# A change to a kernel

A Trainium2 kernel in Tile. Each change is traced through the code before it is run; then its result is given, and at the end why.

## The inputs

From the reference program:

~~~python
D_MODEL = 1024
BATCH = 1
SEQ = 512
DEPTH = 1
HEAD_DIM = 64
NSA_HEADS = 8
NSA_KV_HEADS = 2
SWA_HEADS = 8
SWA_KV_HEADS = 2
N_HEADS = NSA_HEADS + SWA_HEADS
MIX_WIDTH = N_HEADS * HEAD_DIM
CMP_LEN = 32
CMP_STRIDE = 16
CMP_HIDDEN = 128
SEL_LEN = 64
N_SEL = 16
NSA_WINDOW = 512
NSA_Q_BLOCK = 64
SWA_WINDOW = 128
SWA_Q_BLOCK = 128
D_FF = 2816
CONV_W = 3
PLE_DIM = 256
RMS_EPS = 1e-6
NEG_INF = -1e30
FORCE_BONUS = 1e6
NSA_Q_W = NSA_HEADS * HEAD_DIM
NSA_KV_W = NSA_KV_HEADS * HEAD_DIM
NSA_GATE_W = 3 * NSA_HEADS
SWA_Q_W = SWA_HEADS * HEAD_DIM
SWA_KV_W = SWA_KV_HEADS * HEAD_DIM
IN_SPLITS = [NSA_Q_W] + [NSA_KV_W] * 6 + [NSA_GATE_W, SWA_Q_W, SWA_KV_W, SWA_KV_W]
IN_WIDTH = sum(IN_SPLITS)
IN_SPLIT_POINTS = [int(v) for v in np.cumsum(IN_SPLITS)[:-1]]
kernel_name = 'hybrid_nsa_swa_sink_convffn_block'
_drawn_inputs = setup_inputs
def setup_inputs(seed: int = 0) -> dict:
    key = jax.random.key(seed)
    ks = jax.random.split(key, 24)
    f32 = jnp.float32
    L = DEPTH
    def nrm(k, shape, scale):
        return jax.random.normal(k, shape, f32) * scale
    def gain(k):
        return 1.0 + 0.02 * jax.random.normal(k, (L, D_MODEL), f32)
    return {
        'x': nrm(ks[0], (BATCH, SEQ, D_MODEL), 1.0),
        'p': nrm(ks[1], (DEPTH, BATCH, SEQ, PLE_DIM), 1.0),
        'attn_pre_g': gain(ks[2]),
        'w_in': nrm(ks[3], (L, D_MODEL, IN_WIDTH), D_MODEL ** -0.5),
        'cmp_pe_k': nrm(ks[4], (L, CMP_LEN, HEAD_DIM), 0.02),
        'cmp_w1_k': nrm(ks[5], (L, CMP_LEN * HEAD_DIM, CMP_HIDDEN), (CMP_LEN * HEAD_DIM) ** -0.5),
        'cmp_w2_k': nrm(ks[6], (L, CMP_HIDDEN, HEAD_DIM), CMP_HIDDEN ** -0.5),
        'cmp_pe_v': nrm(ks[7], (L, CMP_LEN, HEAD_DIM), 0.02),
        'cmp_w1_v': nrm(ks[8], (L, CMP_LEN * HEAD_DIM, CMP_HIDDEN), (CMP_LEN * HEAD_DIM) ** -0.5),
        'cmp_w2_v': nrm(ks[9], (L, CMP_HIDDEN, HEAD_DIM), CMP_HIDDEN ** -0.5),
        'sinks': nrm(ks[10], (L, SWA_HEADS), 1.0),
        'w_o': nrm(ks[11], (L, MIX_WIDTH, D_MODEL), MIX_WIDTH ** -0.5),
        'attn_post_g': gain(ks[12]),
        'mlp_pre_g': gain(ks[13]),
        'w_gate_up': nrm(ks[14], (L, D_MODEL, 2 * D_FF), D_MODEL ** -0.5),
        'conv_w': nrm(ks[15], (L, CONV_W, D_FF), CONV_W ** -0.5),
        'conv_b': nrm(ks[16], (L, D_FF), 0.01),
        'w_down': nrm(ks[17], (L, D_FF, D_MODEL), D_FF ** -0.5),
        'mlp_post_g': gain(ks[18]),
        'w_ple': nrm(ks[19], (L, PLE_DIM, D_MODEL), PLE_DIM ** -0.5),
        'w_ple_gate': nrm(ks[20], (L, D_MODEL, D_MODEL), D_MODEL ** -0.5),
    }
def setup_inputs(seed=0):
    import zlib
    import numpy as np
    out = dict(_drawn_inputs(seed))
    spreads = {}
    factors = {'cmp_pe_k': 8.0,
     'cmp_pe_v': 6.058,
     'attn_post_g': 3.629,
     'mlp_pre_g': 3.42,
     'conv_b': 23.411,
     'mlp_post_g': 18.652}
    for name, (base, spread) in spreads.items():
        noise = np.random.default_rng([zlib.crc32(name.encode()), seed]).standard_normal(out[name].shape)
        drawn = base * np.exp(spread * noise) if base else spread * noise
        out[name] = __import__('jax').numpy.asarray(drawn.astype(out[name].dtype))
    for name, factor in factors.items():
        out[name] = (out[name] * factor).astype(out[name].dtype)
    return out
~~~

## The kernel

This version passes the check below. Parts that the changes do not touch are left out, as marked.

~~~python
from bisect import insort
from contextlib import contextmanager
import numpy as np
import concourse.bass as bass
import concourse.tile as tile
from concourse import mybir
F32 = mybir.dt.float32
F32R = mybir.dt.float32r
I32 = mybir.dt.int32
AF = mybir.ActivationFunctionType
ALU = mybir.AluOpType
P = 128
T = 512
D = 1024
KC = D // P
NFF = 22
NQT = T // P
HD = 64
NCMP = 32
EPS = 1e-6
BIG = 1e34
SLOPES = [float(np.float32(2.0 ** (-(h + 1) / 2.0))) for h in range(16)]
C_GPRE, C_GPOST, C_GMLP, C_GMPOST = 0, 8, 16, 24
C_CW = 32
C_CB = C_CW + 3 * NFF
C_SINK = C_CB + NFF
C_PEK = C_SINK + 8
C_PEV = C_PEK + 16
NCOL = C_PEV + 16
URGENT = -100000
FILL = 100000
LATE = 200000
SLOTS = {"u": 26, "kn": 4, "p": 6, "pt": 3, "tt": 2, "wh": 6}
BANK = [dict(C="mm", D="mm", U="t", V="t"), dict(C="s", D="o", U="s", V="s"), dict(U="mm", V="mm", C="t", D="t", C1="s", D1="o")]
TTAG = ["p"] * 4 + ["kn", "tt", "pt"] + ["u"] * 5
# ... lines 36 to 43 stand in the diff
HALF = [slice(h * H, (h + 1) * H) for h in range(2)]
TCARGS = dict(schedule_with_timeline_sim=True)
WARM = 9
EARLY = 5
PAIRS = 2
THIRD = (NCMP + 2 * T) // 3
UNITS = 3
SHIFT = {("l", 4): 0.88, ("pe2", 2): -4.0, ("v", 4): 1.95, ("oe", 3): -1.52, ("e", 3): 1.52, ("s", 4): -0.33,
         ("pm", 2): 1.91, ("pn", 2): -0.47, ("g", 4): 1.14, ("oh", 2): 0.97, ("fe", 3): 0.12, ("rc", 3): -1.18,
         ("gc", 2): 1.04, ("m", 4): 0.11, ("n", 4): -2.1}
ORDER = [(k, g, qt) for k in "ns" for g in range(2) for qt in (3, 0, 2, 1)]
PLE_PS = ["mm", "s", "mm", "s", "mm", "s", "o", "s"]
ETAG = ["pt", "u", "u", "u"]
LATE_PS = ["mm", "s", "mm", "s", "s", "mm", "s", "s"]
CYC = ["s", "o", "t", "t", "s", "mm", "s", "mm"]
class Plan:
    LAG = 0.17
    LAGPE = 0.33
    def __init__(self, rooms):
        self.rooms = rooms
        self.ops = {}
        self.users = {}
        self.busy = {p: [] for p in rooms}
    def held(self, room, token):
        self.users[token] = set()
        self.busy[room].append(token)
    def add(self, name, eng, us, rank, f, after=(), take=(), use=(), land=0.0, beside=None):
        assert name not in self.ops, name
        if rank < 100:
            rank += SHIFT.get((name[0], len(name)), 0.0)
        self.ops[name] = (eng, us, rank, f, [a for a in after if a], list(take), land, beside)
        for _, token in take:
# ... lines 76 to 78 left out
    def order(self, free):
# ... lines 80 to 82 left out
        for t, u in self.users.items():
            for n in u:
                uses.setdefault(n, []).append(t)
        for name, op in ops.items():
            after = set(op[4])
            left[name], since[name] = len(after), 0.0
            for a in after:
                assert a in ops, (name, a)
                then.setdefault(a, []).append(name)
        rank = lambda n: ops[n][2]
        for name in sorted(ops, key=rank):
            if not left[name]:
                todo.setdefault(ops[name][0], []).append(name)
        never = 1e9
        def ready(name):
            t, take = since[name], ops[name][5]
            for room in {r for r, _ in take}:
                k = sum(r == room for r, _ in take)
# ... lines 101 to 105 left out
        while len(out) < len(ops):
# ... lines 107 to 128 left out
            out.append((t, name))
# ... lines 130 to 143 left out
    def emit(self, **free):
        for _, name in self.order(free):
            self.ops[name][3]()
class Block:
    def __init__(self, tc, io, ctx):
# ... lines 149 to 155 left out
        self.rp = en(tc.tile_pool(name="rb", bufs=2))
        self.sp = en(tc.tile_pool(name="s", bufs=4))
        self.tp = en(tc.tile_pool(name="tiny", bufs=2))
        self.dp = en(tc.tile_pool(name="away", bufs=1, space=bass.MemoryType.DRAM))
        self.pp = en(tc.tile_pool(name="ps", bufs=1, space=bass.MemoryType.PSUM))
        self.n = 0
        self.ordered = False
# ... lines 163 to 168 left out
        keep = tc.cur_priority
# ... lines 170 to 173 left out
    def nm(self, s):
        self.n += 1
        return f"{self.phase}_{s}_{self.n}"
    def u(self, shape, dtype=F32, tag="u"):
        return self.up.tile(shape, dtype, tag=tag, name=self.nm("u"), bufs=SLOTS[tag])
# ... lines 179 to 186 left out
    def weight(self, src, n=1024, hi_by="act", lo="dve", tag="wh", early=False, keep=False):
# ... lines 188 to 190 left out
        hi, lw = (self.up.tile([P, n], F32R, tag=t, name=self.nm("wh"), bufs=SLOTS[t]) for t in tags)
        if hi_by == "act":
            h = nc.scalar.activation(hi, raw, AF.Copy)
# ... lines 194 to 197 left out
        if keep:
            self.tc.keep_in_program_order(h)
            self.tc.keep_in_program_order(l)
# ... lines 201 to 205 left out
    def mm3(self, ps, wt, off, x, start, stop, keep=False):
# ... lines 207 to 210 left out
        if keep or self.ordered:
            self.tc.keep_in_program_order(r)
# ... lines 213 to 219 left out
    def gemm(self, *a, **k):
        for _ in self.gemm_steps(*a, **k):
# ... lines 222 to 226 left out
    def rstd_col(self, acc, cname, tag="t"):
# ... lines 228 to 230 left out
        for tb in range(n):
            r = nc.tensor.matmul(ps[:, tb : tb + 1], acc[:, tb * P : (tb + 1) * P], self.ones, start=True, stop=True)
            if tb == 0:
                self.tc.keep_in_program_order(r)
        v = self.tiny([P, n], "rv")
        nc.vector.tensor_scalar(v, ps[:, 0:n], 1.0 / D, EPS, op0=ALU.mult, op1=ALU.add)
# ... lines 237 to 239 left out
    def rstd_row(self, y, cname, copy=True, tag="t"):
        nc = self.nc
        pb = self.ps(tag)
        for tb in range(y.shape[1]):
            r = nc.tensor.transpose(pb[:, tb * P : (tb + 1) * P], y[:, tb : tb + 1].broadcast_to([P, P]), self.ident)
            if tb == 0:
                self.tc.keep_in_program_order(r)
# ... lines 247 to 259 left out
    def load_late(self, dst, src):
        self.tc.keep_in_program_order(self.nc.sync.dma_start(dst, src))
# ... lines 262 to 280 left out
    def col(self, i):
        return self.cols[:, i : i + 1]
    def bias_tables(self):
# ... lines 284 to 306 left out
        nc.vector.tensor_scalar(self.nsink, self.cols[:, C_SINK : C_SINK + 8], -1.0, None, op0=ALU.mult)
# ... lines 308 to 311 left out
    def load_x(self):
# ... lines 313 to 317 left out
        keep = self.tc.keep_in_program_order
        raws = []
        for c in range(KC):
# ... lines 321 to 326 left out
            raws.append((xt, wr))
# ... lines 328 to 334 left out
        for c, (xt, wr) in enumerate(raws):
            g = self.u([P, 2, T], F32R)
            hi, lo = (self.u([P, 408], F32R, "wh") for _ in range(2))
            if c == 0:
                squares(0)
                keep(nc.vector.tensor_scalar(g[:, 0, :], xt, self.col(C_GPRE), None, op0=ALU.mult))
                keep(nc.vector.tensor_copy(hi, wr))
            else:
                keep(nc.scalar.activation(g[:, 0, :], xt, AF.Copy, scale=self.col(C_GPRE + c)))
                keep(nc.scalar.activation(hi, wr, AF.Copy))
            keep(nc.vector.tensor_sub(lo, wr, hi.bitcast(F32)))
            keep(nc.vector.scalar_tensor_tensor(g[:, 1, :], xt, self.col(C_GPRE + c), g[:, 0, :].bitcast(F32),
                                                op0=ALU.mult, op1=ALU.subtract))
            self.wv.append((hi, lo))
            self.xg.append(g)
# ... lines 350 to 353 left out
    def v_natural(self):
# ... lines 355 to 358 left out
        for c in range(KC):
            x = self.xg[c]
            hi, lo = self.wv[c]
            for tb in range(NQT):
                ts = slice(tb * P, (tb + 1) * P)
                o = pv[tb][:, :NV]
# ... lines 365 to 370 left out
        for tb in range(NQT):
            v = self.s([P, T])
            nc.scalar.activation(v[:, :NV], pv[tb][:, :NV], AF.Copy, scale=self.r1c[:, tb : tb + 1])
# ... lines 374 to 377 left out
            self.vs.append(vt)
# ... lines 379 to 381 left out
            nc.vector.reciprocal(self.gate[:, tb, :], e)
    def proj_weight(self, f, lo="dve"):
        return self.weight(self.io["win"][f], lo=lo)
    def proj(self, wt, f=None):
# ... lines 386 to 391 left out
        else:
            nc.vector.scalar_tensor_tensor(v, ps, self.qscale[:, f : f + 1], self.r1b, op0=ALU.mult, op1=ALU.mult)
        t = self.u([P, 2, T], F32R, "tt")
        nc.scalar.activation(t[:, 0, :], v, AF.Copy)
# ... lines 396 to 413 left out
    def compress_in(self, w, c_pe):
# ... lines 415 to 434 left out
        nc.scalar.activation(hi, xf, AF.Copy)
        nc.vector.tensor_sub(lo, xf, hi.bitcast(F32))
        return hi, lo
    def compress(self, hi, lo, w1):
# ... lines 439 to 443 left out
        for half in range(2):
            w1t = self.weight(w1[half], early=True)
            for cc in range(4):
                c = half * 4 + cc
                wh, wl = (w[:, cc * 256 : cc * 256 + 256] for w in w1t)
                nc.tensor.matmul(o, hi[:, c, :], wh, start=c == 0, stop=False)
                nc.tensor.matmul(o, hi[:, c, :], wl, start=False, stop=False)
                nc.tensor.matmul(o, lo[:, c, :], wh, start=False, stop=c == KC - 1)
        rs = self.s([P, 256])
        nc.scalar.activation(rs[:NX], o, AF.Copy)
        return rs
    def compress_hidden(self, rs):
# ... lines 456 to 459 left out
        self.tc.keep_in_program_order(nc.tensor.transpose(pt[:, 0:NX], rs[:NX, 0:128], self.ident[:NX, :NX]))
        nc.tensor.transpose(pt[:, 128 : 128 + NX], rs[:NX, 128:256], self.ident[:NX, :NX])
        ab = self.s([P, 2, NX])
        nc.scalar.activation(ab, pt[:, 0:256].rearrange("p (a n) -> p a n", a=2)[:, :, :NX], AF.Copy)
# ... lines 464 to 470 left out
    def first_q(self, f):
        self.phase = "projq"
        self.ordered = True
        for _ in self.proj_q(self.proj_weight(f), f):
            pass
        self.ordered = False
    def compress_out(self, hk, hv):
# ... lines 478 to 487 left out
        self.tc.keep_in_program_order(nc.tensor.matmul(o, w2[:, 0:128], gk, start=True, stop=True))
        for g in range(2):
            nc.tensor.matmul(pk[0:31, 128 + 64 * g : 192 + 64 * g], gv[:, g, :], w2[:, 128:192], start=True, stop=True)
        for g in range(2):
# ... lines 492 to 495 left out
            nc.vector.tensor_scalar(hi, o[:, g, :], 1.0, None, op0=ALU.mult)
# ... lines 497 to 502 left out
        for i in range(1, 4):
            nc.scalar.activation(self.vc[32 * i : 32 * i + 31], self.vc[0:31].bitcast(F32), AF.Copy)
# ... lines 505 to 507 left out
    def scale_rows(self, ap, col, gate=1.0):
        self.tc.keep_in_program_order(self.nc.gpsimd.tensor_scalar(ap, ap, col, gate, op0=ALU.mult, op1=ALU.mult))
    def score(self, o, lhs, kh, kl):
        keep = self.tc.keep_in_program_order
        keep(self.nc.tensor.matmul(o, lhs, kh, start=True, stop=False))
        keep(self.nc.tensor.matmul(o, lhs, kl, start=False, stop=True))
    def soft(self, dst, src, bias, slope, first, out):
        self.tc.keep_in_program_order(self.nc.vector.tensor_tensor_reduce(
            dst, src, bias, op0=ALU.add, op1=ALU.min, scale=slope, scalar=first, accum_out=out))
    def exp(self, p, nm, sm):
        self.tc.keep_in_program_order(self.nc.scalar.activation(p, p, AF.Exp, bias=nm, scale=-1.0, accum_out=sm))
    def plan_units(self, plan, qready):
        nc, a = self.nc, plan.add
        keep = self.tc.keep_in_program_order
# ... lines 522 to 526 left out
        group = [[] for _ in range(4)]
        for i, (kind, g, qt) in enumerate(units):
# ... lines 529 to 678 left out
            for j, (b, kb) in enumerate(blocks):
# ... lines 680 to 696 left out
                def high(j=j, u=u):
                    t = u["t", j] = self.u([P, 2, T], F32R, "pt")
                    keep(nc.scalar.activation(t[:, 0, :], u["pt", j], AF.Copy))
# ... lines 700 to 711 left out
                def high_c(r, j=j, u=u, i=i, place=place):
                    t = self.pair[i % PAIRS]
                    keep(nc.scalar.activation(place(r, False, t), u["pt", j][32 * r : 32 * r + 32, :P], AF.Copy))
# ... lines 715 to 727 left out
                if b < 2:
                    op(("h", i, j), "ACT", 0.475, y, high, [("t", i, j)], [("P", ("P", i, j))], [("pt", i, j)])
# ... lines 730 to 742 left out
            def out_up(u=u):
                u["up"] = self.s([P, T], F32, "as")
                keep(nc.scalar.activation(u["up"][0:64, :], u["po"][64:128, :], AF.Copy))
# ... lines 746 to 751 left out
            def out_high(u=u, k=k, qt=qt):
                if self.mixt[k] is None:
                    self.mixt[k] = [self.u([P, 2, T], F32R) for _ in range(2)]
                keep(nc.scalar.activation(self.mixt[k][0][:, :, qt * P : (qt + 1) * P], u["of"], AF.Copy))
# ... lines 756 to 766 left out
            group[k].append(i)
# ... lines 768 to 771 left out
    def plan_projections(self, plan, order, due, given):
        nc, io, a = self.nc, self.io, plan.add
        keep = self.tc.keep_in_program_order
        ready = {}
        for n, f in enumerate(order):
# ... lines 777 to 781 left out
            def high(z=z):
                z["w"] = [self.u([P, D], F32R, "wh") for _ in range(2)]
                keep(nc.scalar.activation(z["w"][0], z["raw"], AF.Copy))
# ... lines 785 to 791 left out
            def finish(part, f=f, z=z):
                self.phase = "fill"
                if part == 0:
                    z["v"] = self.s([P, T])
                    if f == 8:
                        keep(nc.vector.tensor_mul(z["v"], z["ps"], self.r1b))
                    else:
                        keep(nc.vector.scalar_tensor_tensor(z["v"], z["ps"], self.qscale[:, f : f + 1], self.r1b,
                                                            op0=ALU.mult, op1=ALU.mult))
                elif part == 1:
                    z["t"] = self.u([P, 2, T], F32R, "tt")
                    keep(nc.scalar.activation(z["t"][:, 0, :], z["v"], AF.Copy))
                else:
                    keep(nc.gpsimd.tensor_sub(z["t"][:, 1, :], z["v"], z["t"][:, 0, :].bitcast(F32)))
# ... lines 806 to 818 left out
            if f in given:
                for t in ("wh", "wl"):
                    plan.held("wh", (t, f))
            else:
                a(("w", f), "SP", 1.5, rank - 100, load, (), [("wr", ("raw", f))], land=2.0)
                a(("wh", f), "ACT", 0.95, 0.9 * n - 1.5, high, [("w", f)], [("wh", ("wh", f)), ("wh", ("wl", f))], [("raw", f)])
                a(("wl", f), "POOL", 2.35, 0.9 * n - 1.3, low, [("wh", f)], (), [("raw", f)])
            for c in range(KC):
                last = c == KC - 1
                a(("f", f, c), "PE", 3 * 0.227, rank + c, lambda c=c, step=step: step(c), [("f", f, c - 1) if c else None if f in given else ("wl", f)],
                  [] if c else [("mm", ("mm", f))], [("wh", f), ("wl", f), ("mm", f)] + ([("xg", j) for j in range(KC)] if last else []))
            for part, (eng, us) in enumerate((("DVE", 0.66), ("ACT", 0.52), ("POOL", 1.25))):
                a(("fe", f, part), eng, us, due[f], lambda part=part, finish=finish: finish(part),
                  [("fe", f, part - 1) if part else ("f", f, KC - 1)],
                  [[("s", ("fv", f))], [("tt", ("ft", f))], []][part],
# ... lines 834 to 839 left out
    def plan_out(self, plan, mixed):
        nc, io, a = self.nc, self.io, plan.add
        keep = self.tc.keep_in_program_order
        self.mo = []
        self.x1 = []
# ... lines 845 to 848 left out
        def high(c, half, tag):
            t = z["w", c, half] = [self.u([P, 4 * P], F32R, tag) for _ in range(2)]
            keep(nc.scalar.activation(t[0], z["raw", c, half], AF.Copy))
# ... lines 852 to 864 left out
        def out(c, first):
            if first == 0 and c % 2 == 0:
                self.mo.append(self.u([P, 2, T]))
            m = self.mo[c // 2][:, c % 2, :]
            if first == 0:
                keep(nc.scalar.activation(m, z["ps", c, 0], AF.Copy))
# ... lines 871 to 878 left out
        for c in range(KC):
            for half in range(2):
                rank = 2000 + 1000 * half + 10 * c
                tag = "tt" if half and c == 0 else "wh"
# ... lines 883 to 885 left out
                a(("oh", c, half), "ACT", 0.53, (9.5, 12.2)[half] + 0.5 * c, lambda c=c, half=half, tag=tag: high(c, half, tag),
# ... lines 887 to 910 left out
    def plan_norm(self, plan, z):
        nc, io, a = self.nc, self.io, plan.add
        keep = self.tc.keep_in_program_order
        mm = nc.tensor.matmul
        phase = "r2"
        at = slice
# ... lines 917 to 927 left out
        def high(key, tags):
            z["w", key] = [self.u([P, D], F32R, t) for t in tags]
            keep(nc.scalar.activation(z["w", key][0], z["raw", key], AF.Copy))
# ... lines 931 to 935 left out
        parts += [(f"up{i}", io["gu"][i], "wr", tags, 16.5 + 0.2 * i if i < NB else 23.0 + 2 * (i - NB))
                  for i, tags in enumerate((("wh", "wh"), ("wh", "wh"), ("tt", "tt"), ("u", "u"), ("wh", "wh"), ("p", "p")))]
        for n, (key, src, room, tags, rank) in enumerate(parts):
# ... lines 939 to 941 left out
            op(("hi", key), "ACT", 0.95, rank, lambda key=key, tags=tags: high(key, tags),
# ... lines 943 to 945 left out
        def back(j):
            self.x1.append(self.u([P, 2, T], F32, "p"))
            keep(nc.sync.dma_start(self.x1[j], io["xT"][:, 2 * j : 2 * j + 2, :]))
        for j in range(4):
            op(("x1", j), "SP", 1.6, 3100 + j, lambda j=j: back(j), [end, ("x1", j - 1) if j else None], [("p", ("x1", j))], land=2.2)
            plan.users["x1", j].add("end")
        e = [None] * 4
        def ple(i):
            ps = z["ple", i] = self.ps(PLE_PS[i])
            wh, wl = z["w", f"ple{i // 4}"]
            xh, xl = z["w", "pT"]
            for k in range(2):
                c, x = at((i % 4 * 2 + k) * P, (i % 4 * 2 + k) * P + P), at(k * T, k * T + T)
                r = mm(ps, wh[:, c], xh[:, x], start=k == 0, stop=False)
                keep(r)
                mm(ps, wl[:, c], xh[:, x], start=False, stop=False)
                mm(ps, wh[:, c], xl[:, x], start=False, stop=k == 1)
        def ple_out(i):
            if i % 2 == 0:
                e[i // 2] = self.u([P, 2, T], F32, ETAG[i // 2])
            keep(nc.scalar.activation(e[i // 2][:, i % 2, :], z["ple", i], AF.Copy))
        for i in range(KC):
# ... lines 968 to 972 left out
            if i % 2:
                op(("ea", i // 2), "SP", 0.8, 3200, lambda j=i // 2: self.e.append(self.away(e[j])),
                   [("pe2", i), ("ea", i // 2 - 1) if i > 1 else None], (), [("e", i // 2)], land=3.0)
        def col():
            z["col"] = self.ps("t")
            for tb in range(NQT):
                keep(mm(z["col"][:, tb : tb + 1], z["sq", 0][:, tb * P : tb * P + P], self.ones, start=True, stop=True))
        def mean():
            z["mean"] = self.tiny([P, NQT], "rv")
            keep(nc.vector.tensor_scalar(z["mean"], z["col"][:, 0:NQT], 1.0 / D, EPS, op0=ALU.mult, op1=ALU.add))
# ... lines 983 to 985 left out
        def row():
            z["row"] = self.ps("t")
            for tb in range(NQT):
                keep(nc.tensor.transpose(z["row"][:, tb * P : tb * P + P], z["root"][:, tb : tb + 1].broadcast_to([P, P]), self.ident))
        op(("col",), "PE", 0.9, 3900, col, [("sa", KC - 1)], [("pt", "col")], [("sq", 0)])
        op(("mean",), "DVE", 0.15, 19.0, mean, [("col",)], (), ["col"])
        op(("root",), "POOL", 1.0, 19.0, root, [("mean",)])
        op(("row",), "PE", 0.5, 3900, row, [("root",)], [("pt", "row")])
        def n1(c):
            m = self.mo[c // 2][:, c % 2, :]
            keep(nc.vector.scalar_tensor_tensor(m, m, self.col(C_GPOST + c), z["row"], op0=ALU.mult, op1=ALU.mult))
        def n2(c):
            x = self.x1[c // 2][:, c % 2, :]
            keep(nc.vector.tensor_add(x, x, self.mo[c // 2][:, c % 2, :]))
        def nh(c):
            self.h2.append(self.u([P, 2, T], F32R))
            keep(nc.scalar.activation(self.h2[c][:, 0, :], self.x1[c // 2][:, c % 2, :], AF.Copy, scale=self.col(C_GMLP + c)))
        def nl(c):
            h = self.h2[c]
            keep(nc.vector.scalar_tensor_tensor(h[:, 1, :], self.x1[c // 2][:, c % 2, :], self.col(C_GMLP + c),
                                                h[:, 0, :].bitcast(F32), op0=ALU.mult, op1=ALU.subtract))
        def nq(c):
            keep(nc.scalar.activation(self.mo[c // 2][:, c % 2, :], self.x1[c // 2][:, c % 2, :], AF.Square))
# ... lines 1009 to 1021 left out
        for c in range(KC):
            before = lambda name: (name, c - 1) if c else None
            op(("n1", c), "DVE", 0.66, 20.0 + c, lambda c=c: n1(c), [("row",), before("n1")], (), ["row"])
            op(("n2", c), "DVE", 0.61, 20.1 + c, lambda c=c: n2(c), [("n1", c), ("x1", c // 2)])
# ... lines 1026 to 1037 left out
        def fifth(c):
            if c == 0:
                self.pss.append(self.ps(CYC[0]))
            self.ordered = True
            self.gemm(self.pss[NB], [w[:, c * P : c * P + P] for w in z["w", f"up{NB}"]], [self.h2[c]], c == 0, c == KC - 1)
            self.ordered = False
# ... lines 1044 to 1055 left out
        def col3():
            z["col3"] = self.ps("t")
            for tb in range(NQT):
                keep(mm(z["col3"][:, tb : tb + 1], self.acc3[:, tb * P : tb * P + P], self.ones, start=True, stop=True))
        def mean3():
            z["mean3"] = self.tiny([P, NQT], "rv")
            keep(nc.vector.tensor_scalar(z["mean3"], z["col3"][:, 0:NQT], 1.0 / D, EPS, op0=ALU.mult, op1=ALU.add))
# ... lines 1063 to 1065 left out
        def row3():
            z["row3"] = self.ps("t")
            for tb in range(NQT):
                keep(nc.tensor.transpose(z["row3"][:, tb * P : tb * P + P], z["root3"][:, tb : tb + 1].broadcast_to([P, P]), self.ident))
        def copy3():
            self.r3 = self.rp.tile([P, T], F32, tag="rb", name="r3b")
            keep(nc.vector.tensor_copy(self.r3, z["row3"]))
# ... lines 1073 to 1077 left out
    def attention(self):
        io = self.io
        run = lambda gen: [None for _ in gen]
# ... lines 1081 to 1100 left out
        self.ks = [self.u([P, 2, T], F32R) for _ in range(2)]
        plan = Plan({"p": 6, "P": 3, "ps": 3, "pt": 2, "po": 1, "mm": 2, "wr": 2, "wh": 6, "tt": 2, "s": 4, "as": 2, "un": UNITS, "u": 26, "kn": 4, "pair": PAIRS})
# ... lines 1103 to 1115 left out
        for i, (kind, _, qt) in enumerate(ORDER):
# ... lines 1117 to 1130 left out
    def norm_half(self, h, r, g, mo, x1, hs):
        nc = self.nc
        keep = self.tc.keep_in_program_order
        ts = HALF[h]
        for c in range(KC + 1):
            if c < KC:
                m = mo[c // 2][:, c % 2, ts]
                x = x1[c // 2][:, c % 2, ts]
                if h == 0:
                    hs.append(self.u([P, 2, T], F32R))
                keep(nc.vector.scalar_tensor_tensor(m, m, self.col(g + c), r[:, :H], op0=ALU.mult, op1=ALU.mult))
                keep(nc.vector.tensor_add(x, x, m))
                keep(nc.scalar.activation(hs[c][:, 0, ts], x, AF.Copy))
            if c > 0:
                x = x1[(c - 1) // 2][:, (c - 1) % 2, ts]
# ... lines 1146 to 1148 left out
    def away(self, t):
        d = self.dp.tile(list(t.shape), F32, tag=self.nm("away"), name=self.nm("away"))
        self.nc.sync.dma_start(d, t)
        return d
# ... lines 1153 to 1156 left out
    def conv_gelu(self, j):
# ... lines 1158 to 1160 left out
        w = lambda k: self.col(C_CW + 3 * j + k)
        nc.scalar.activation(c0, a[:, 2 : T + 2], AF.Identity, bias=self.col(C_CB + j), scale=w(2))
        nc.vector.scalar_tensor_tensor(c0, a[:, 1 : T + 1], w(1), c0, op0=ALU.mult, op1=ALU.add)
        nc.vector.scalar_tensor_tensor(c0, a[:, 0:T], w(0), c0, op0=ALU.mult, op1=ALU.add)
        nc.scalar.activation(c0, c0, AF.Gelu_apprx_tanh)
        return c0
    def split_y(self, j, c0):
        nc = self.nc
        y = self.u([P, 2, T], F32R, YTAG[j])
        nc.scalar.activation(y[:, 0, :], c0, AF.Copy)
        nc.vector.tensor_sub(y[:, 1, :], c0, y[:, 0, :].bitcast(F32))
        self.y.append(y)
    def finish_y(self, j, c0, u):
        nc = self.nc
        if j < DIRECT:
            nc.vector.tensor_mul(c0, u, c0)
            self.split_y(j, c0)
            return
        nc.vector.tensor_mul(self.y_room(j), u, c0)
    def y_room(self, j):
        i = (j - DIRECT) % 2
        if i == 0:
            self.yf.append(self.u([P, 2, T], F32))
        return self.yf[-1][:, i, :]
    def mlp_tile(self, j, pa, pu):
        nc = self.nc
        nc.vector.tensor_mul(self.am[j % 2][:, 2:], pa, self.r3)
        c0 = self.conv_gelu(j)
        nc.gpsimd.tensor_mul(c0, c0, self.r3)
        self.finish_y(j, c0, pu)
    def token_sums(self):
        nc = self.nc
# ... lines 1193 to 1219 stand in the diff
        keep = self.tc.keep_in_program_order
        mm = nc.tensor.matmul
        vec, act = nc.vector, nc.scalar
        Q, W = KC // 2, D // 2
        sub, add = vec.tensor_sub, vec.tensor_add
        plan = []
        at = lambda t, f: plan.append((t, len(plan), f))
        start, base = {}, 0.0
        js = range(NPLAIN, NFF)
        for j in js:
            start[j] = base
            base += 10.1 if j in SEVEN else 10.9
        w, st = {}, {}
        def bank():
            self.nps += 1
            return self.ps(CYC[(self.nps - 1) % 8])
        def load(j):
            w[j] = x = {"m": []}
            for i in range(2):
                t = self.u([P, D], F32, "tt") if i else self.wrp.tile([P, D], F32, tag="wr", name=self.nm("wr"))
                keep(nc.sync.dma_start(t, io["gu"][2 * j + i]))
                x["m"].append(t)
        def high(j, k, src, tags):
            hi, lo = (self.u([P, D], F32R, t) for t in tags)
            w[j][k] = (hi, lo, src)
            keep(act.activation(hi, src, AF.Copy))
        def low(j, k):
            hi, lo, src = w[j][k]
            keep(sub(lo, src, hi.bitcast(F32)))
        def sums(j, n):
# ... lines 1250 to 1254 left out
            if n == 1:
                w[j]["s24"] = self.u([P, D], F32, "tt")
                keep(sub(w[j]["s24"][:, :W], s13[:, :W], m0[:, :W]))
            if n == 2:
                keep(sub(w[j]["s24"][:, W:], m0[:, W:], w[j]["s24"][:, :W]))
            if n == 3:
                keep(sub(s13[:, W:], m0[:, :W], m1[:, :W]))
        def last_high(j):
            w[j]["x"] = x = self.u([P, 2, W], F32R, "wh")
            keep(act.activation(x[:, 0, :], w[j]["m"][1][:, W:], AF.Copy))
        def last_low(j):
            x = w[j]["x"]
            keep(sub(x[:, 1, :], w[j]["m"][1][:, W:], x[:, 0, :].bitcast(F32)))
        def product(j, n):
            z = st[j]
            if n in (0, 2, 4):
                z["p"].append(bank()[:, :H])
# ... lines 1272 to 1278 left out
            for p in range(Q):
                x = self.ht[p][b]
# ... lines 1281 to 1285 left out
                mm(ps, hi[:, o], x[:, 1, :], start=False, stop=p == Q - 1, skip_group_check=not fresh)
        def evict(j, n):
            z = st[j]
            a = self.am[j % 2]
            if n == 0:
                z["s"] = self.sp.tile([P, H], F32, tag="s1", name=self.nm("s1"), bufs=2)
                keep(act.activation(z["s"], z["p"][0], AF.Copy))
                z["e"] = self.s([P, 2, H], tag="as")
            if n in (1, 3):
                keep(act.activation(z["e"][:, n // 2, :], z["p"][0], AF.Copy))
            if n == 2:
                keep(add(a[:, 2 : 2 + H], z["s"], z["p"][1]))
            if n == 4:
                keep(add(z["e"][:, 1, :], z["e"][:, 1, :], z["p"][2]))
            if n == 6:
                keep(add(a[:, 2 + H :], z["e"][:, 0, :], z["p"][2]))
        def plain(j, i):
            ps = bank()
            st[j]["p"].append(ps)
            self.ordered = True
            self.gemm(ps, w[j][i][:2], self.hn)
            self.ordered = False
        def conv(j, n):
            a, z = self.am[j % 2], st[j]
            wk = lambda k: self.col(C_CW + 3 * j + k)
            if n == 0:
                z["c"] = self.s([P, T])
                keep(act.activation(z["c"], a[:, 2 : T + 2], AF.Identity, bias=self.col(C_CB + j), scale=wk(2)))
            elif n < 3:
                keep(vec.scalar_tensor_tensor(z["c"], a[:, 2 - n : T + 2 - n], wk(2 - n), z["c"], op0=ALU.mult,
                                              op1=ALU.add))
            else:
                keep(act.activation(z["c"], z["c"], AF.Gelu_apprx_tanh))
        def finish(j):
            z = st[j]
            y = self.y_room(j)
            if j in SEVEN:
                for i, u in enumerate((z["p"][0], z["e"][:, 1, :])):
                    t = slice(i * H, i * H + H)
# ... lines 1325 to 1331 stand in the diff
        at(-4.6, lambda j=j: conv(j, 0))
        at(-4.0, lambda j=j: conv(j, 1))
# ... lines 1334 to 1340 stand in the diff
            at(b - 7.0, lambda j=j: load(j))
            st[j] = {"p": []}
            if j in SEVEN:
                at(b - 1.0, lambda j=j: sums(j, 0))
                at(b - 0.4, lambda j=j: sums(j, 1))
                at(b + 0.2, lambda j=j: sums(j, 2))
                at(b + 0.8, lambda j=j: sums(j, 3))
                at(b + 0.4, lambda j=j: high(j, 0, w[j]["m"][0], ("wh", "wh")))
                at(b + 1.4, lambda j=j: low(j, 0))
                at(b + 1.85, lambda j=j: last_high(j))
                at(b + 2.55, lambda j=j: last_low(j))
                at(b + 2.9, lambda j=j: high(j, 1, w[j]["s24"], ("p", "p")))
                at(b + 3.95, lambda j=j: low(j, 1))
                at(b + 4.7, lambda j=j: high(j, 2, w[j]["s13"], ("p", "pt")))
                at(b + 6.75, lambda j=j: low(j, 2))
                late = G if j - 1 in SEVEN else 0.0
                end = 7 if j + 1 in SEVEN else 6
                for n in range(7):
                    s = t + G * ((0, 1, 2, 3, 4, 5, 0) if late else (0, 2, 1, 4, 3, 6, 0))[n] + (late if n in (1, 2, 3, 4, 5) else 0.0)
                    if n == 0 and j - 1 == SEVEN[0]:
                        s = start[j - 1] + 5 * G
                    if n == 6:
                        s = start.get(j + 1, base) + (G if j + 1 in SEVEN else -0.01)
                    at(s, lambda j=j, n=n: product(j, n))
                    at(s + G * (2.1 if n == 4 and not late else 1) + (-0.02 if n == 0 and late == 0.0 else 0.2), lambda j=j, n=n: evict(j, n))
                at(s + G + 0.95, lambda j=j: conv(j, 0))
                at(s + G + 2.2, lambda j=j: conv(j, 1))
                at(s + G + 2.85, lambda j=j: conv(j, 2))
                at(s + G + 3.5, lambda j=j: conv(j, 3))
# ... lines 1370 to 1376 stand in the diff
                at(t + 6.2, lambda j=j: conv(j, 0))
                at(t + 6.8, lambda j=j: conv(j, 1))
                at(t + 7.45, lambda j=j: conv(j, 2))
                at(t + 8.1, lambda j=j: conv(j, 3))
                at(t + 11.1, lambda j=j: finish(j))
        for t, _, f in sorted(plan, key=lambda x: x[:2]):
            f()
    def mlp_up(self):
        self.phase = "mlpup"
        nc, io = self.nc, self.io
        am = self.u([P, 2, T + 2], F32, "kn")
        self.am = [am[:, i, :] for i in range(2)]
        for a in self.am:
            nc.gpsimd.memset(a[:, 0:2], 0.0)
        self.y = []
        ROT = self.ROT
        pss = self.pss
        raws = []
        for i in range(2):
            raws.append(self.u([P, D], F32))
            self.load_late(raws[i], io["gu"][NB + 2 + i])
        ahead = self.ahead()
        ahead += [self.weight(r, early=True) for r in raws]
        tiles = [(j, i) for j in range(NB // 2, NPLAIN) for i in range(2)]
        self.yf = []
        pp = {}
        sums = self.token_sums()
        for n, (j, i) in enumerate(tiles):
            if n == 0:
                pp[j, i] = pss[NB]
            else:
                wt = ahead.pop(0) if ahead else self.weight(io["gu"][2 * j + i])
                pp[j, i] = self.ps(CYC[n % 8])
                self.ordered = n < 4
                self.gemm(pp[j, i], wt, self.h2)
                self.ordered = False
            if n == 0:
                for k in range(NB // 2):
# ... lines 1415 to 1421 stand in the diff
        self.phase = "mlpup"
        for j in range(DIRECT, NFF):
            self.split_y(j, self.yf[(j - DIRECT) // 2][:, (j - DIRECT) % 2, :])
    def mlp_down(self):
        self.phase = "mlpdown"
        nc, io = self.nc, self.io
        acc = self.s([P, T])
        yo = [self.u([P, 2, T])]
        ks = [range(0, 8), range(8, 16), range(16, NFF)]
        self.pgw = []
        first = []
        for c in range(2):
            ps = self.ps(self.ROT[c])
# ... lines 1435 to 1441 stand in the diff
        run = lambda gen, n: [next(gen, None) for _ in range(n)]
        first = self.norm_half(0, r, C_GMPOST, yo, self.x1, self.x2)
        run(first, 4)
        end(0)
        end(1)
        a1 = acc[:, HALF[1]]
        self.pss = [self.ps(t) for t in ("s", "s", "mm", "mm")]
        run(first, 1)
        self.gate_half(0, range(0, 3))
        y = self.rstd_col(a1, "r4b")
        run(first, 2)
        self.gate_half(0, range(3, 5))
        r = self.rstd_row(y, "r4b", copy=False, tag="o")
        run(first, 2)
        second = self.norm_half(1, r, C_GMPOST, yo, self.x1, self.x2)
        run(second, KC + 1)
        self.gate_half(0, range(5, KC))
        self.gate_half(1, range(KC))
    def down_pairs(self, acc, yo, first):
        nc, io = self.nc, self.io
        keep = self.tc.keep_in_program_order
        mm = nc.tensor.matmul
        vec, act = nc.vector, nc.scalar
        sub, add = vec.tensor_sub, vec.tensor_add
        W = 2 * P
        G, X = 14 * 0.36, 15 * 0.227
        plan = []
        at = lambda t, f: plan.append((t, len(plan), f))
        plain = [self.y[j] for j in PLAIN]
        yt, w, st = {}, {}, [{} for _ in range(3)]
        halves = lambda x: x.rearrange("p (a t) -> p a t", a=2)
        def token(t, n):
            if n == 0:
                b = self.yf[t].rearrange("p a (b t) -> p (a b) t", b=2)
                x = self.u([P, 4, H], F32)
                keep(sub(x[:, 0:2, :], b[:, 1:4:2, :], b[:, 0:2, :]))
                keep(sub(x[:, 2, :], b[:, 3, :], x[:, 0, :]))
                keep(sub(x[:, 3, :], b[:, 2, :], x[:, 2, :]))
# ... lines 1480 to 1484 left out
            keep(act.activation(d[:, 0, :], v, AF.Copy))
            keep(sub(d[:, 1, :], v, d[:, 0, :].bitcast(F32)))
            yt[t].append(d)
            if i == 1:
                tiles = [self.y[DIRECT + 2 * t + i] for i in range(2)] + yt[t][1:]
                yt[t] = [x[:, :, i * H : i * H + H] for x in tiles for i in range(2)]
# ... lines 1491 to 1493 left out
        def high(u, key="raw", n=D, tags=("wh", "wh")):
            z = w[u]
            z[key, 0], z[key, 1] = (self.u([P, n], F32R, t) for t in tags)
            keep(act.activation(z[key, 0], z[key][:, :n], AF.Copy))
# ... lines 1498 to 1500 left out
        def sums(u, n):
# ... lines 1502 to 1508 left out
            if n == 1:
                keep(sub(q[1], q[0], a[0]))
            if n == 2:
                keep(sub(q[2], a[0], a[3]))
            if n == 3:
                keep(sub(q[3], a[1], q[1]))
# ... lines 1515 to 1547 left out
        def blocks(c, n):
            z = {k: x[0] for k, x in st[c]["z"].items()}
            if n == 0:
                st[c]["q"], st[c]["r"] = (self.s([P, T]) for _ in range(2))
                st[c]["s"] = self.sp.tile([P, H], F32, tag="s1", name=self.nm("s1"), bufs=2)
                keep(act.activation(st[c]["q"][:, :H], z["U"][:, :H], AF.Copy))
            q, r, u = st[c]["q"], st[c]["r"], st[c]["s"]
            if n == 1:
                keep(add(u, q[:, :H], z["U"][:, H:]))
                keep(add(q[:, H:], u, z["V"][:, H:]))
            if n == 2:
                keep(add(r[:, :H], u, z["V"][:, :H]))
                keep(add(r[:, H:], r[:, :H], z["V"][:, H:]))
        def join(c, i):
            if i == 0:
                yo.append(self.u([P, 2, T]))
# ... lines 1564 to 1569 left out
        def begun(c):
            m = yo[0][:, c, :]
            keep(act.activation(m, first[c], AF.Copy))
# ... lines 1573 to 1581 left out
        for u in xs(0) + gs(0) + xs(1)[:2] + gs(1) + xs(1)[2:] + gs(2) + xs(2):
            units.append((u, t))
            t += 1.8 if u[:2] == (2, "x") else X if u[1] == "x" else G * (3 / 7, 4 / 7)[u[2]]
        when = dict(units)
        begin = [t for _, t in units]
        for n, (u, t) in enumerate(units):
            b = begin[n - 2] if n > 1 else (-9.6, -4.2)[n]
            early = min(b - 5.5, t - 9.0)
            if u[1] == "x":
# ... lines 1591 to 1595 left out
                tags = ("p", "p") if u == (2, "x", 1, 1) else ("wh", "wh")
                at(b + 0.3, lambda u=u, tags=tags: high(u, "raw", 5 * P, tags))
# ... lines 1598 to 1609 left out
            if part == 0:
                at(early, lambda v=v: load(v, io["dn2"][v[0]][v[1]]))
                at(b + 0.3, lambda v=v: high(v, "raw", 3 * W))
# ... lines 1613 to 1615 left out
            else:
                at(b + 0.3, lambda v=v: high(v, "sum"))
# ... lines 1618 to 1626 left out
        def fetch(n):
            away, i = (self.x1, n) if n < 4 else (self.e, n - 4)
            t = self.u([P, 2, T], F32, ("u", "u", "u", "p", "pt", "p", "p", "p")[n])
            keep(nc.sync.dma_start(t, away[i]))
            away[i] = t
        def gate(n, k):
# ... lines 1633 to 1636 left out
            if k == 1:
                high(u, tags=(("tt", "pt"), ("kn", "pt"), ("tt", "u"), ("u", "u"))[n])
            if k == 2:
                low(u)
                self.pgw.append((w[u]["raw", 0], w[u]["raw", 1]))
# ... lines 1642 to 1655 left out
        def out(h, i, n):
            if len(yo) < 4:
                yo.append(self.u([P, 2, T]))
            m = yo[3][:, i, HALF[h]]
            key = ("o", h, i)
            if n == 0:
                name = "CD"[i] + ("1" if h else "")
                keep(add(m, st[2]["qr"[i]][:, HALF[h]], st[2]["z"][name][0][:, HALF[0]]))
                w[key] = self.s([P, H])
# ... lines 1665 to 1686 left out
        for t, _, f in sorted(plan, key=lambda x: x[:2]):
# ... lines 1688 to 1694 left out
    def ple_gate(self):
# ... lines 1696 to 1698 left out
        for c in range(KC):
# ... lines 1700 to 1704 left out
            for n, (a, b) in enumerate(pieces):
                if c >= NB:
                    ps = self.ps(self.ROT[(c + 1 + n) % 8])
                    self.ordered = c == KC - 1
                    self.gemm(ps[:, a:b], wt, [x[:, :, a:b] for x in self.x2])
                    self.ordered = False
# ... lines 1711 to 1714 left out
                nc.vector.tensor_add(o, s, self.x1[c // 2][:, c % 2, a:b])
# ... lines 1716 to 1727 left out
def tiles(w):
    k, f = w.shape
    return np.ascontiguousarray(w.reshape(k // P, P, f // P, P).transpose(2, 1, 0, 3).reshape(f // P, P, k))
def layout(a):
# ... lines 1732 to 1736 left out
    cols = np.concatenate([
        colmat(a["attn_pre_g"][0]), colmat(a["attn_post_g"][0]), colmat(a["mlp_pre_g"][0]), colmat(a["mlp_post_g"][0]),
        a["conv_w"][0].reshape(3, NFF, P).transpose(2, 1, 0).reshape(P, 3 * NFF), colmat(a["conv_b"][0]),
        np.broadcast_to(a["sinks"][0], (P, 8)), pe(a["cmp_pe_k"][0]), pe(a["cmp_pe_v"][0]),
    ], axis=1)
    win = tiles(np.concatenate([w[:, 0:512], w[:, 1304:1816], w[:, 1816:1944], w[:, 768:896], w[:, 1024:1152],
# ... lines 1743 to 1746 left out
    gu = tiles(a["w_gate_up"][0])
    down = tiles(a["w_down"][0]).reshape(KC, P, NFF, P)
    pairs = down[2:].reshape(3, 2, P, NFF, P)
# ... lines 1750 to 1753 left out
    gu = np.stack([gu[:NFF], gu[NFF:]], axis=1).reshape(2 * NFF, P, D)
    wple = tiles(a["w_ple"][0]).reshape(2, 4, P, 256).transpose(0, 2, 1, 3).reshape(2, P, 1024)
    k2, v2 = a["cmp_w2_k"][0], a["cmp_w2_v"][0]
    r = {
        "xT": chunked(x), "pT": chunked(a["p"][0, 0]), "cols": cols, "win": win, "wv": wv,
        "w1k": w1(a["cmp_w1_k"][0]), "w1v": w1(a["cmp_w1_v"][0]), "w2": np.concatenate([k2, k2, v2], axis=1),
        "wo": tiles(a["w_o"][0]), "gu": gu, "down": down[:2].reshape(2, P, NFF * P), "dn2": dn2, "dnx": dnx,
        "wple": wple, "wpg": tiles(a["w_ple_gate"][0]),
# ... lines 1762 to 1766 left out
    data = layout({k: np.asarray(v) for k, v in inputs.items()})
# ... lines 1768 to 1777 left out
~~~

## The check

Each version is built for the chip and then run in the instruction-level simulator with its race detector on. The run must end, and the outputs must be finite and agree with the reference within bounds. A version can fail by a data race, a semaphore race, a deadlock, NaN or inf, wrong values, a read of memory that it has not written, or a refusal by the build. The simulator fills memory that was never written with NaN and refuses most reads of bytes that still belong to an earlier tile. Tile gives a tile its slot at its first write; tiles of one tag take their slots in the order in which the code first writes them, while other ready work may be reordered; a deadlock over slots is found when the kernel is built.

## Change 1, to the kernel above

~~~diff
--- before.py
+++ after.py
@@ -36,8 +36,9 @@
 PLAIN = [0, 1, 2, *range(15, NFF)]
 YTAG = ["kn"] * 3 + ["tt"] + ["p"] * 2 + ["pt"] * 2 + ["u"] * 14
 LASTCUT = 352
-NPLAIN = 8
-SEVEN = range(9, NFF)
+FORMS = (2.0, 5.0)
+NPLAIN = 5
+SEVEN = range(8, NFF)
 DIRECT = 3
 NB = 4
 H = T // 2
@@ -1193,27 +1194,44 @@
         Q = KC // 2
         self.hn = [None] * KC
         self.ht = []
+        self.tb = []
         flat = lambda x: x.rearrange("p a t -> p (a t)")
         for p in range(Q):
             self.phase = "sums"
             b = self.u([P, 4, H], F32)
+            self.tb.append(b)
             for i in range(2):
                 c = p + Q * i
-                nc.vector.scalar_tensor_tensor(flat(b[:, 2 * i : 2 * i + 2, :]), self.x1[c // 2][:, c % 2, :],
-                                               self.col(C_GMLP + c), self.r3, op0=ALU.mult, op1=ALU.mult)
-            t = self.u([P, 4, H], F32)
-            nc.vector.tensor_sub(t[:, 0:2, :], b[:, 1:4:2, :], b[:, 0:2, :])
-            nc.vector.tensor_sub(t[:, 2, :], b[:, 3, :], t[:, 0, :])
-            nc.vector.tensor_sub(t[:, 3, :], b[:, 2, :], t[:, 2, :])
-            tiles = [self.u([P, 2, T], F32R) for _ in range(4)]
-            for d, x in zip(tiles, (b[:, 0:2, :], b[:, 2:4, :], t[:, 0:2, :], t[:, 2:4, :])):
-                nc.scalar.activation(d[:, 0, :], flat(x), AF.Copy)
-                nc.vector.tensor_sub(d[:, 1, :], flat(x), d[:, 0, :].bitcast(F32))
-            self.hn[p], self.hn[p + Q] = tiles[:2]
-            self.ht.append([x[:, :, i * H : i * H + H] for x in (tiles[0], tiles[1], *tiles[2:]) for i in range(2)])
+                x = flat(b[:, 2 * i : 2 * i + 2, :])
+                nc.vector.scalar_tensor_tensor(x, self.x1[c // 2][:, c % 2, :], self.col(C_GMLP + c), self.r3, op0=ALU.mult, op1=ALU.mult)
+                self.hn[c] = d = self.u([P, 2, T], F32R)
+                nc.scalar.activation(d[:, 0, :], x, AF.Copy)
+                nc.vector.tensor_sub(d[:, 1, :], x, d[:, 0, :].bitcast(F32))
             self.phase = "mlpup"
             yield
-        self.x1 = [self.away(x) for x in self.x1]
+    def token_form(self, p, n):
+        keep = self.tc.keep_in_program_order
+        sub = self.nc.vector.tensor_sub
+        b = self.tb[p]
+        if n == 0:
+            t = self.u([P, 4, H], F32)
+            self.tt = [t, [self.hn[p], self.hn[p + KC // 2]]]
+            keep(sub(t[:, 0:2, :], b[:, 1:4:2, :], b[:, 0:2, :]))
+            return
+        t, tiles = self.tt
+        if n == 1:
+            keep(sub(t[:, 2, :], b[:, 3, :], t[:, 0, :]))
+            keep(sub(t[:, 3, :], b[:, 2, :], t[:, 2, :]))
+            return
+        i = (n - 2) // 2
+        x = t[:, 2 * i : 2 * i + 2, :].rearrange("p a t -> p (a t)")
+        if n % 2 == 0:
+            tiles.append(self.u([P, 2, T], F32R))
+            keep(self.nc.scalar.activation(tiles[-1][:, 0, :], x, AF.Copy))
+        else:
+            keep(sub(tiles[-1][:, 1, :], x, tiles[-1][:, 0, :].bitcast(F32)))
+        if n == 5:
+            self.ht.append([x[:, :, i * H : i * H + H] for x in tiles for i in range(2)])
     def up_rest(self, pending):
         nc, io = self.nc, self.io
         self.phase = "strassen"
@@ -1325,7 +1343,13 @@
                     keep(vec.tensor_mul(y[:, t], z["c"][:, t], u))
             else:
                 keep(vec.tensor_mul(y, z["p"][1], z["c"]))
+        def away(n):
+            self.x1[n] = self.away(self.x1[n])
         G = 1.44
+        for n in range(4):
+            at(0.5 + 0.8 * n, lambda n=n: away(n))
+            for k in range(6):
+                at(FORMS[0] + FORMS[1] * n + (0.0, 0.6, 0.7, 1.4, 1.35, 2.2)[k], lambda n=n, k=k: self.token_form(n, k))
         j = NPLAIN - 1
         st[j] = {"p": pending}
         at(-5.2, lambda j=j: keep(vec.tensor_mul(self.am[j % 2][:, 2:], pending[0], self.r3)))
@@ -1334,7 +1358,7 @@
         at(-3.35, lambda j=j: conv(j, 2))
         at(-2.7, lambda j=j: conv(j, 3))
         at(-2.0, lambda j=j: nc.gpsimd.tensor_mul(st[j]["c"], st[j]["c"], self.r3))
-        at(0.3, lambda j=j: finish(j))
+        at(1.9, lambda j=j: finish(j))
         for j in js:
             b = start[j] - (10.5 if j == NPLAIN else start[j] - start[j - 1])
             t = start[j]
@@ -1370,7 +1394,7 @@
                 at(s + G + 5.0, lambda j=j: finish(j))
             else:
                 for i in range(2):
-                    at(b + 2.0 + 3 * i, lambda j=j, i=i: high(j, i, w[j]["m"][i], ("wh", "wh") if i else ("p", "p")))
+                    at(b + 2.0 + 3 * i, lambda j=j, i=i: high(j, i, w[j]["m"][i], ("wh", "wh") if i or j == NPLAIN else ("p", "p")))
                     at(b + 3.0 + 3 * i, lambda j=j, i=i: low(j, i))
                     at(t + 5.44 * i, lambda j=j, i=i: plain(j, i))
                 at(t + 5.64, lambda j=j: keep(act.activation(self.am[j % 2][:, 2:], st[j]["p"][0], AF.Copy)))
@@ -1415,7 +1439,7 @@
                     self.mlp_tile(k, pss[2 * k], pss[2 * k + 1])
             if i == 1 and j < NPLAIN - 1:
                 self.mlp_tile(j, pp[j, 0], pp[j, 1])
-            if i == 1 and j >= NPLAIN - 6:
+            if n > 0:
                 next(sums, None)
         self.nps = len(tiles)
         self.up_rest([pp[j, i] for i in range(2)])
@@ -1435,7 +1459,9 @@
             first.append(ps)
             for k in ks:
                 wt = self.weight(io["down"][c][:, k.start * P : k.stop * P], len(k) * P)
+                self.ordered = True
                 self.gemm(ps, wt, [self.y[j] for j in k], k.start == 0, k.stop == NFF)
+                self.ordered = False
         r, end = self.down_pairs(acc, yo, first)
         self.phase = "norm"
         self.x2 = []
~~~

### Trace

1. The diff in order.
 - Constants: `FORMS = (2.0, 5.0)`; `NPLAIN` 8 to 5; `SEVEN` from `range(9, NFF)` to `range(8, NFF)`.
 - `token_sums`: keeps `b` in `self.tb`; of its F32R tiles writes only the eight `self.hn` (tag "u"); its four difference forms and the store of `x1` leave.
 - New `token_form(p, n)`: six steps writing `t` [P,4,H] and two [P,2,T] F32R tiles, tag "u", and appending to `self.ht`.
 - `up_rest`: new `away(n)` for `x1`; 24 plan entries for `token_form`; `finish(4)` moves from 0.3 to 1.9; first plain weight of `j == NPLAIN` takes "wh" and not "p".
 - `mlp_up`: `next(sums, None)` whenever `n > 0`.
 - `mlp_down`: the gemm is wrapped by `self.ordered`.

2. Do the generator calls still cover every chunk? `tiles` is j = 2, 3, 4 with i = 0, 1, so n = 0..5. Calls at n = 1, 2, 3, 4 run p = 0, 1, 2, 3; the call at n = 5 only ends the generator. `hn[p]` and `hn[p+4]` are written in each trip, so all eight exist before `plain(5, 0)`. `self.r3` was already read at n = 0 by `mlp_tile`. This closes.

3. Do the gate/up weights match the tiles? `raws` holds `gu[6]` and `gu[7]`, which is j = 3, for n = 2 and 3; n = 4 and 5 load `gu[8]` and `gu[9]`, j = 4. `ahead()` supplies n = 1; its body is left out and unchanged. The pending pair is (4,0) and (4,1), and `js` begins at 5. Row coverage of j has no gap.

4. PSUM rotation. The loop takes `CYC[1..5]` = o, t, t, s, mm; `nps` = 6, so `bank()` continues with `CYC[6]` = s, then mm, s, o, t, t, reaching index 12 for the first seven-product tile. The eight entries of `CYC` hold three s, two mm, two t, one o, matching the plan's rooms 3, 2, 2, 1. Each entry returns eight allocations later. `finish(4)` at 1.9 reads index 5 (mm), whose bank is next wanted at index 13, after j = 8 starts at 32.7. The later finish does not block it.

5. Tag "p", 6 slots: four `x1` tiles plus the two weight tiles of `up5`. `high(6, 0)` at 2.0 takes two; the `up5` weights were read at n = 1. `high(7, 0)` at 12.9 comes after the four `away` at 0.5, 1.3, 2.1, 2.9. For j = 5 the write falls at -8.5, before those stores, and "wh" is used instead. Tag "wh", 6 slots: 5.0, 5.1 and 6.1 pairs make six; 7.1 at 15.9 follows `plain(5, 0)` at 0. No cycle appears.

6. Tag "u", 26 slots. During the loop: h2 8, b 4, hn 8, yf 1, which is 21, with `raws` consumed early. Later: hn 8, form tiles growing to 8, remaining b, one t, a few yf; h2 is released after n = 5. It fits.

7. `finish` order and `y_room`: j = 3 opens `yf[0]`, j = 4 fills its second half at 1.9, j = 5 opens `yf[1]` at 11.1, j = 6 at 22.0, j = 7 at 32.9. The order stays ascending, so `self.yf[-1]` is right.

8. Are all forms ready for the first product? The offsets are `(0.0, 0.6, 0.7, 1.4, 1.35, 2.2)[k]` added to 2.0 + 5.0 n. For n = 3 the last falls at 19.2, well before `product(8, 0)` at 32.7. Readiness in time closes, but the list is not monotone: k = 3 has 1.4 and k = 4 has 1.35.

9. Does that inversion matter? The emission is `for t, _, f in sorted(plan, key=lambda x: x[:2]): f()`. For form 0 the times are 2.0, 2.6, 2.7, 3.4, 3.35, 4.2, so the calls run k = 0, 1, 2, 4, 3, 5. `token_form` locates its destination by `tiles[-1]`.
 - k = 2: i = 0, appends tile A, ACT writes `A[:, 0, :]` from `t[:, 0:2]`.
 - k = 4: i = 1, appends tile B, ACT writes `B[:, 0, :]` from `t[:, 2:4]`.
 - k = 3: i = 0, x = `t[:, 0:2]`, and `tiles[-1]` is now B. DVE writes `B[:, 1, :]` = x - `B[:, 0, :]`.
 - k = 5: i = 1, DVE writes `B[:, 1, :]` again, now with the right remainder.
 Then `self.ht.append` stores hn[p], hn[p+4], A, B halves. `A[:, 1, :]` has no writer at all. The inversion repeats at 8.35 before 8.4, 13.35 before 13.4 and 18.35 before 18.4, so all four forms have it.

10. Could another line write or avoid `A[:, 1, :]`? The old block wrote `d[:, 1, :]` in the same loop trip as `d[:, 0, :]`; it is removed. The name `self.tt[1]` is reset at the next n = 0, and nothing else writes `A[:, 1, :]`. The reader is `mm(ps, hi[:, o], x[:, 1, :], ...)` with `x = self.ht[p][b]`. The table choosing b is left out, but A holds t0 = b1 - b0 and t1 = b3 - b1, two operands of a seven-product scheme that makes four differences and appends all of them. Those reads reach 512 columns per partition that were never written under this tile; the slot belonged to an earlier "u" tile.

11. `mlp_down`: ordered matmuls for c = 0, 1 precede the kept matmuls of `down_pairs`, matching their data order, and the split of y is emitted earlier. No cycle is visible on the printed lines.

12. Ranking. The missing write of the low half is fixed when the instructions are emitted and does not depend on schedule. No printed line gives an earlier build refusal or deadlock. Forecast: the first strassen product that takes A reads bytes still owned by an earlier tile or never written, and the simulator refuses it. Forecast: the first strassen product that takes a difference tile reads bytes still owned by an earlier tile or never written, and the simulator refuses it.

Verdict before the run: it reads memory that it has not written, or goes out of bounds (chance of passing: 3 in 100).

### Result

The version read memory that it had not written, or went out of bounds.

~~~text
RuntimeError: Attempt to read data for sbuf tensor strassen_u_763_3638 (id: 541) accessed memory that's potentially conflicting with
  - nsa_u_471_2267 (line 179, 
~~~

## Trying a fix

Step 9 found it. `strassen_u_763_3638` fits a difference tile of `token_form`, whose `[:, 1, :]` half has no writer after `1.35` overtakes `1.4`; its bytes still belong to `nsa_u_471_2267`, allocated at line 179 in `u`. Indexing by `2 + i` makes the destination independent of emission order.

~~~diff
--- before.py
+++ after.py
@@ -1230,5 +1230,5 @@
             keep(self.nc.scalar.activation(tiles[-1][:, 0, :], x, AF.Copy))
         else:
-            keep(sub(tiles[-1][:, 1, :], x, tiles[-1][:, 0, :].bitcast(F32)))
+            keep(sub(tiles[2 + i][:, 1, :], x, tiles[2 + i][:, 0, :].bitcast(F32)))
         if n == 5:
             self.ht.append([x[:, :, i * H : i * H + H] for x in tiles for i in range(2)])
~~~

`tiles` starts with two `hn` tiles, so k = 3 writes index 2 and k = 5 writes index 3; both exist by then in the order 0, 1, 2, 4, 3, 5. Every low half gets its own remainder before `ht` is read. No tile, slot or instruction is added. The remaining risk is a slot deadlock or a wrong value that the refused read hid, perhaps in the ordered gemm of `mlp_down`. Chance of passing: 85 in 100.

The patched version passed the check.

The run confirms that the fault is cured and that the suspected trouble in `mlp_down` does not appear; the patched version was not run on a chip. No order is added and no part of the change is given up. "Independent of emission order" is false: k = 2 must still precede k = 3 and k = 4, and k = 4 precede k = 5. Rising offsets in the six-entry list would also mend it; no run tested that.

## Why change 1 failed

The deciding rule is that the simulator refuses most reads of bytes still owned by an earlier tile, this one among them; it comes from the stated check and the message, and the missing write from the code. Before the change, both halves of `d` were filled in one loop trip, so no offset could part them. A chip (not run) would multiply stale bytes into the products, so it would be harmed too.

The trace in hindsight. The trace reached the real cause. Step 9 decided it by sorting the six times and following `tiles[-1]`, and step 10 found no other writer. The `u` in the tensor names comes from `self.nm("u")`, so the names do not show the tag. Step 6's count of "a few yf" stops before the end of the phase: `y_room` opens ten `yf` tiles for j = 3 to 21, nine of them while the eight `hn` and eight form tiles are still in use, which makes 25 of the 26 slots. Its "It fits" rested on lifetimes partly in left-out lines, and steps 5 and 11 on what was visible; the patched version passed, so no slot deadlock arises. The table choosing `b` is left out, but the refused read of a tile that `self.u` made in the strassen phase, and the pass of the patched version, agree with a difference tile being used.

To carry over. When a block is split into steps placed by time offsets, sort the offsets and replay any step that finds its tile by position, such as `tiles[-1]`, checking that each half of each tile gets its own writer.
